# A change to a kernel

A Trainium2 kernel in raw Bass. Each change is traced through the code before it is run; then its result is given, and at the end why.

## The inputs

From the reference program:

~~~python
D_MODEL = 1024
BATCH = 1
SEQ = 256
DEPTH = 1
POOL_WIDTH = D_MODEL // 2
POOL_WINDOWS = (2, 4, 8, 16)
N_POOL_GROUPS = 4
POOL_GROUP = POOL_WIDTH // N_POOL_GROUPS
HEAD_DIM = 64
N_Q_HEADS = (D_MODEL // 2) // HEAD_DIM
N_KV_HEADS = N_Q_HEADS // 4
Q_PER_KV = N_Q_HEADS // N_KV_HEADS
ATTN_WIDTH = N_Q_HEADS * HEAD_DIM
KV_WIDTH = N_KV_HEADS * HEAD_DIM
WINDOW = 128
BLOCK = 128
N_BUCKETS = 32
MAX_DISTANCE = 128
N_EXPERTS = 32
TOP_K = 4
D_FF = D_MODEL
SWIGLU_LIMIT = 7.0
SWIGLU_ALPHA = 1.702
RMS_EPS = 1e-5
IN_WIDTH = POOL_WIDTH + ATTN_WIDTH + 2 * KV_WIDTH + 2 * D_MODEL
SPLITS = (POOL_WIDTH,
          POOL_WIDTH + ATTN_WIDTH,
          POOL_WIDTH + ATTN_WIDTH + KV_WIDTH,
          POOL_WIDTH + ATTN_WIDTH + 2 * KV_WIDTH,
          POOL_WIDTH + ATTN_WIDTH + 2 * KV_WIDTH + D_MODEL)
kernel_name = "hybrid_pool_swa_sink_moe"
_drawn_inputs = setup_inputs
def setup_inputs(seed: int = 0) -> dict:
    key = jax.random.key(seed)
    ks = jax.random.split(key, 20)
    f32 = jnp.float32
    n = lambda k, shape, s: jax.random.normal(k, shape, f32) * s
    return {
        "x": n(ks[0], (BATCH, SEQ, D_MODEL), 1.0),
        "norm1_g": 1.0 + n(ks[1], (DEPTH, D_MODEL), 0.02),
        "w_in": n(ks[2], (DEPTH, D_MODEL, IN_WIDTH), D_MODEL ** -0.5),
        "pool_w": n(ks[3], (DEPTH, N_POOL_GROUPS, POOL_GROUP, POOL_GROUP), POOL_GROUP ** -0.5),
        "pool_scale": 1.0 + n(ks[4], (DEPTH, POOL_WIDTH), 0.02),
        "w_pool_proj": n(ks[5], (DEPTH, POOL_WIDTH, D_MODEL), POOL_WIDTH ** -0.5),
        "sinks": n(ks[6], (DEPTH, N_Q_HEADS), 1.0),
        "w_attn_proj": n(ks[7], (DEPTH, ATTN_WIDTH, D_MODEL), ATTN_WIDTH ** -0.5),
        "w_out": n(ks[8], (DEPTH, D_MODEL, D_MODEL), D_MODEL ** -0.5),
        "norm2_g": 1.0 + n(ks[9], (DEPTH, D_MODEL), 0.02),
        "w_router": n(ks[10], (DEPTH, D_MODEL, N_EXPERTS), D_MODEL ** -0.5),
        "b_router": n(ks[11], (DEPTH, N_EXPERTS), 0.01),
        "w_up": n(ks[12], (DEPTH, N_EXPERTS, D_MODEL, 2 * D_FF), D_MODEL ** -0.5),
        "b_up": n(ks[13], (DEPTH, N_EXPERTS, 2 * D_FF), 0.01),
        "w_down": n(ks[14], (DEPTH, N_EXPERTS, D_FF, D_MODEL), D_FF ** -0.5),
        "b_down": n(ks[15], (DEPTH, N_EXPERTS, D_MODEL), 0.01),
        "rel_bias": n(ks[16], (N_BUCKETS, N_Q_HEADS), 0.5),
        "final_g": 1.0 + n(ks[17], (D_MODEL,), 0.02),
    }
def setup_inputs(seed=0):
    import zlib
    import numpy as np
    out = dict(_drawn_inputs(seed))
    spreads = {}
    factors = {'sinks': 2.829, 'b_up': 8.0, 'b_down': 8.0, 'final_g': 2.871}
    for name, (base, spread) in spreads.items():
        noise = np.random.default_rng([zlib.crc32(name.encode()), seed]).standard_normal(out[name].shape)
        drawn = base * np.exp(spread * noise) if base else spread * noise
        out[name] = __import__('jax').numpy.asarray(drawn.astype(out[name].dtype))
    for name, factor in factors.items():
        out[name] = (out[name] * factor).astype(out[name].dtype)
    return out
~~~

## The kernel

This version passes the check below. Parts that the changes do not touch are left out, as marked.

~~~python
import math
from contextlib import ExitStack
import numpy as np
import concourse.bass as bass
from concourse import mybir
F32 = mybir.dt.float32
I32 = mybir.dt.int32
ALU = mybir.AluOpType
ACT = mybir.ActivationFunctionType
AX = mybir.AxisListType
P = 128
D = 1024
SEQ = 256
TT = SEQ // P
KD = D // P
POOL_WIDTH = 512
POOL_WINDOWS = (2, 4, 8, 16)
NG = len(POOL_WINDOWS)
PAD = max(POOL_WINDOWS)
HEADS, KV_HEADS, HD = 8, 2, 64
ATTN_WIDTH = HEADS * HD
KW = ATTN_WIDTH // P
WINDOW = 128
N_BUCKETS, MAX_DISTANCE = 32, 128
MASKED = -1e30
E, TOP_K = 32, 4
LIMIT, ALPHA, EPS = 7.0, 1.702, 1e-5
SLOTS = P // 2
PASSES = E // 2
ROUNDS = SEQ // SLOTS - 1
LISTED = 16
NJ, CH = 4, 512
CF = CH // 2
UNRANKED = 1024.0
R = 10
SLOT = KD * CH
LANDED = 16
BIAS_PASS = 2
C_U, C_KV, C_Q, C_GP, W_POOL, C_GPA, W_ATTN, C_GA, C_GA2, W_OUT0, W_OUT1 = range(11)
MIXER_LOADS = 11
W_IN_LOAD = [C_U, C_Q, C_KV, C_GP, C_GPA, C_GA, C_GA2]
GATE_POOL_AT = POOL_WIDTH + ATTN_WIDTH + 2 * KV_HEADS * HD
GATE_ATTN_AT = GATE_POOL_AT + D
KK, MH = 4, 2
UP_LOADS = 2 * KK
LOADS = UP_LOADS + 2 * MH
EXPERTS_AT = MIXER_LOADS + 1
ALL_LOADS = EXPERTS_AT + PASSES * LOADS
FIRST, LAST = 0, PASSES - 1
IN_PARTS = ([(FIRST, LOADS - 2), (FIRST, LOADS - 1), (FIRST + 1, 0), (FIRST + 1, 1), (FIRST + 1, 2), (FIRST + 1, 3)]
            + [(LAST, load) for load in range(UP_LOADS - 2, LOADS)])
def in_pairs(g):
    return FIRST + 1 < g < LAST - 2
def up_place(g, kk, e):
    return 4 * (kk // 2) + 2 * e + kk % 2 if in_pairs(g) else 2 * kk + e
def down_place(g, m, e):
    return UP_LOADS + (2 * e + m if in_pairs(g) else 2 * m + e)
def down_row(g, i):
    return i % 2 if in_pairs(g) else (i - UP_LOADS) // 2
def up_row(g, i):
    return 2 * (i // 4) + i % 2 if in_pairs(g) else i // 2
def count_landed():
    loads = [len(range(slot, MIXER_LOADS, R)) for slot in range(R)]
    at = {}
# ... lines 65 to 75 left out
LANDED_AT, LANDED_LOADS = count_landed()
UNITS = ([(f"xT{m}", "act") for m in range(4)]
# ... lines 78 to 88 left out
UNIT = {name: n for n, (name, _) in enumerate(UNITS)}
def t5_bucket(dist):
    max_exact = N_BUCKETS // 2
    d = np.maximum(dist, 1).astype(np.float32)
    large = max_exact + (np.log(d / max_exact) / math.log(MAX_DISTANCE / max_exact)
                         * (N_BUCKETS - max_exact)).astype(np.int32)
    large = np.minimum(large, N_BUCKETS - 1)
    return np.where(dist < max_exact, dist, large).astype(np.int32)
def bucket_map():
    dist = 2 * WINDOW - 1 - np.arange(3 * WINDOW)
    inside = (dist >= 0) & (dist < WINDOW)
    rows = np.zeros((N_BUCKETS + 1, 3 * WINDOW), np.float32)
    rows[t5_bucket(np.clip(dist, 0, None))[inside], np.flatnonzero(inside)] = 1.0
    rows[N_BUCKETS, ~inside] = MASKED
    return rows
def hybrid_block_kernel(nc, x, norm1_g, w_in, pool_w, pool_scale, w_pool_proj, sinks, w_attn_proj,
# ... lines 105 to 109 left out
    skew = nc.dram_tensor("skew", [HEADS, 3 * WINDOW], F32, kind="Internal").ap()
    with ExitStack() as ctx:
        def sb(name, shape, dt=F32):
            return ctx.enter_context(nc.sbuf_tensor(name, shape, dt))
        def sem(name):
            return ctx.enter_context(nc.semaphore(name))
        ring = sb("ring", [P, R, SLOT])
        bank = [ctx.enter_context(nc.psum_tensor(f"bank{i}", [P, CH], F32)) for i in range(8)]
        acc = sb("acc", [P, TT, D])
# ... lines 119 to 124 left out
        m_buf = sb("m_buf", [P, 2 * D])
# ... lines 126 to 133 left out
        spreadT = u_buf[:, 4 * P:6 * P]
# ... lines 135 to 142 left out
        swi = sb("swi", [P, 3 * CF])
        glu, lin, sig = (swi[:, n * CF:(n + 1) * CF] for n in range(3))
        gate_buf = sb("gate_buf", [P, CF])
        gateT, gate4 = gate_buf[:, :], gate_buf[:, :].rearrange("p (t j e) -> p t j e", t=TT, j=NJ)
# ... lines 147 to 155 left out
        ones, before = row_buf[:, 0:P], row_buf[:, P:2 * P]
# ... lines 157 to 189 left out
        parts = y[:, 0:SEQ]
# ... lines 191 to 234 left out
        glu_ready, lin_ready = sem("glu_ready"), sem("lin_ready")
# ... lines 236 to 247 left out
        y0_copied, y1_copied = sem("y0_copied"), sem("y1_copied")
# ... lines 249 to 251 left out
        spreadT_done, spreadT_copied = sem("spreadT_done"), sem("spreadT_copied")
        scatter_done = sem("scatter_done")
        added = sem("added")
        scaled_ready, result0_ready, result1_ready = sem("scaled_ready"), sem("result0_ready"), sem("result1_ready")
        def emptied_at(name):
            if name == "rstd_rows":
                return hT_ready, KD
            if name.startswith("outT"):
                return x1T_ready, int(name[4:]) + 5
            if name == "squares":
                return std_ready, 2 * TT
            n = UNIT[name]
            by = UNITS[n][1]
            return emptied[by], sum(b == by for _, b in UNITS[:n + 1])
        def load_at(n):
            return full[n % R], LANDED * (n // R + 1)
        up_banks, down_banks, turn_bank, gather_bank = bank[0:4], bank[4:6], bank[6], bank[7]
        def scatter_bank(q, last):
            return bank[(6, 7, 4, 5)[q] if last else (6, 4, 5, 7)[q]]
        def gate_bufs(j, last):
            at = y if j % 2 and last else swi
            return [at[:, n * CF:(n + 1) * CF] for n in range(3)]
        def slot_of(load):
            return (EXPERTS_AT + load) % R
        block = ctx.enter_context(nc.Block())
        @block.sync
        def _(sp):
            def load_w_in(n, c):
                wide = min(CH, w_in_d.shape[1] - c * CH)
                sp.dma_start(ring[:, n % R, 0:KD * wide].rearrange("p (k n) -> p k n", k=KD),
                             w_in_d[:, c * CH:c * CH + wide].rearrange("(k p) n -> p k n", p=P)).then_inc(full[n % R], LANDED)
            def load_rows(n, src):
                sp.dma_start(ring[:, n % R, :].rearrange("p (k n) -> p k n", n=D),
                             src.rearrange("(k p) n -> p k n", p=P)).then_inc(full[n % R], LANDED)
            def load_expert(slot, load, pair):
                dst = ring[:, slot, :]
                if load < UP_LOADS:
                    kk, e = load // 2, load % 2
                    src = w_up_d[bass.ds(pair * 2 + e, 1)].rearrange("e (p k) n -> p (e k n)", p=P)
                    sp.dma_start(dst, src[:, kk * SLOT:(kk + 1) * SLOT]).then_inc(full[slot], LANDED)
                else:
                    m, e = (load - UP_LOADS) // 2, load % 2
                    src = w_down_d[bass.ds(pair * 2 + e, 1), m * CH:(m + 1) * CH, :].rearrange("e (p k) n -> p (e k n)", p=P)
                    sp.dma_start(dst, src).then_inc(full[slot], LANDED)
            def load_two(g, i):
                slot, e = slot_of(g * LOADS + i), (i // 2) % 2
                if i < UP_LOADS:
                    kk = 2 * (i // 4)
                    src = w_up_d[2 * g + e:2 * g + e + 1].rearrange("e (p k) n -> p (e k n)", p=P)[:, kk * SLOT:(kk + 2) * SLOT]
                else:
                    src = w_down_d[2 * g + e:2 * g + e + 1].rearrange("e (p k) n -> p (e k n)", p=P)
                sp.dma_start(ring[:, slot:slot + 2, :].rearrange("p s n -> p (s n)"), src).then_inc(full[slot], LANDED)
            def load_half(slot, g, load, h, landed):
                part = slice(h * SLOT // 2, (h + 1) * SLOT // 2)
                e = load % 2
                if load < UP_LOADS:
                    src = w_up_d[2 * g + e:2 * g + e + 1].rearrange("e (p k) n -> p (e k n)", p=P)
                    src = src[:, (load // 2) * SLOT:(load // 2 + 1) * SLOT]
                else:
                    m = (load - UP_LOADS) // 2
                    src = w_down_d[2 * g + e:2 * g + e + 1, m * CH:(m + 1) * CH, :].rearrange("e (p k) n -> p (e k n)", p=P)
                sp.dma_start(ring[:, slot, part], src[:, part]).then_inc(landed, 16)
            def load_tail(n):
                src = w_down_d[2 * LAST:2 * LAST + 2, CH:2 * CH, n * CH:(n + 1) * CH].rearrange("e (p k) n -> p e k n", p=P)
                dst = ring[:, slot_of(LAST * LOADS + LOADS - 2 + n), :].rearrange("p (e k n) -> p e k n", e=2, n=CH)
                parts = [slice(0, 4)] if n == 0 else [slice(0, 2), slice(2, 4)]
                for i, ks in enumerate(parts):
                    for e in range(2):
                        sp.dma_start(dst[:, e, ks, :], src[:, e, ks, :]).then_inc(tail_landed[n + i], 16)
# ... lines 321 to 340 left out
            def wait_freed(g, load):
                back = load - R
                if back < 0:
                    back, g = back + LOADS, g - 1
                m, kk = down_row(g, back), up_row(g, back)
                if back >= UP_LOADS:
                    sp.wait_ge(down_done, MH * g + m + 1)
                elif kk == KK - 1:
                    sp.wait_ge(cols_done, NJ * (g + 1))
                else:
                    sp.wait_ge(up_done, (KK - 1) * g + kk + 1)
# ... lines 352 to 413 left out
        def _(pool):
# ... lines 415 to 435 left out
            for step in range(NG):
# ... lines 437 to 441 left out
                nc.gpsimd.tensor_tensor(dst[:, step:NG, PAD:], src[:, step:NG, PAD:],
                                        src[:, step:NG, PAD - far:PAD + SEQ - far], ALU.add).then_inc(summed, 1)
                src = dst
            for t in range(TT):
# ... lines 446 to 449 left out
            for j in range(NJ):
                glu, lin, sig = gate_bufs(j, True)
                pool.wait_ge(gated_ready, LAST * NJ + (j + 1))
                pool.wait_ge(sigmoid_ready, LAST * NJ + (j + 1))
                nc.gpsimd.tensor_tensor(hid[:, j * CF:(j + 1) * CF], lin, sig, ALU.mult).then_inc(hid_ready, 1)
            pool.wait_ge(extra_ready, 1)
            extras = pool.value_load(n_extra[0:1, 0:1], min_val=0, max_val=LISTED)
            pool.wait_ge(fin_loaded, 16)
            for t in range(TT):
                pool.wait_ge(added, (extras + PASSES) * 4 + (t - 3))
                nc.gpsimd.tensor_tensor(result[:, t, 0:CH], acc[:, t, 0:CH], fin_g[:, 0:CH], ALU.mult).then_inc(scaled_ready, 1)
        @block.scalar
        def _(act):
# ... lines 463 to 466 left out
            def link(ins):
                steps[0] += 1
                ins.then_inc(act_step, 1)
                act.wait_ge(act_step, steps[0])
# ... lines 471 to 477 left out
            for m in range(4):
                act.wait_ge(unit_done, UNIT[f"xT{m}"] + 1)
                nc.scalar.copy(xT[:, 2 * m:2 * m + 2, :].rearrange("p k t -> p (k t)"), bank[UNIT[f"xT{m}"] % 8][:, :]).then_inc(emptied["act"], 1)
            act.dma_start(pwt, pool_w[0].rearrange("g c d -> c g d")).then_inc(pw_loaded, 16)
            act.dma_start(snk, sinks[0].partition_broadcast(P)).then_inc(sinks_loaded, 16)
            act.dma_start(w_rt, w_router[0].rearrange("(k p) e -> p k e", p=P)).then_inc(router_loaded, 16)
            act.dma_start(b_rt[:, :], b_router[0].partition_broadcast(P)).then_inc(router_loaded, 16)
            act.dma_start(g2, norm2_g[0].rearrange("(k p) -> p k", p=P), allow_slow_non_contiguous=True).then_inc(g2_loaded, 16)
            act.dma_start(psc, pool_scale[0].rearrange("(k p) -> p k", p=P), allow_slow_non_contiguous=True).then_inc(psc_loaded, 16)
            act.dma_start(g2x[:, :], norm2_g[0].rearrange("(p k) -> p k", p=P)).then_inc(g2x_loaded, 16)
            for i in range(2):
# ... lines 489 to 506 left out
            def gate_sigmoid(n):
                u = UNIT[gates[n]]
                act.wait_ge(unit_done, u + 1)
                if n >= 2:
                    act.wait_ge(*emptied_at(gates[n - 2]))
                nc.scalar.activation(swi[:, (n % 2) * CF:(n % 2 + 1) * CF], bank[u % 8][:, 0:SEQ],
                                     ACT.Sigmoid).then_inc(sig_ready, 1)
            for c in range(KD - 1):
                gate_sigmoid(c)
            for i in range(1, 6, 2):
# ... lines 517 to 519 left out
                dst = dst.rearrange("p h k q -> p (h k q)") if i < 4 else dst.rearrange("p h q -> p (h q)")
                nc.scalar.copy(dst, bank[u % 8][:, :]).then_inc(emptied["act"], 1)
            for c in range(KD - 1, 2 * KD):
                gate_sigmoid(c)
            act.wait_ge(unit_done, UNIT[f"gate_attn{KD - 1}"] + 1)
            nc.scalar.copy(x1T[:, KD // 2:KD, :], xT[:, KD // 2:KD, :]).then_inc(xT_moved, 1)
            link(nc.scalar.activation(warm, eps, ACT.Sqrt))
            for c in range(KD):
# ... lines 528 to 539 left out
                nc.scalar.activation(x1r[:, t, :].rearrange("p (k c q) -> p k c q", k=KD, c=KD)[:, :, 4 * half:4 * half + 4, :],
                                     bank[UNIT[f"back{j}"] % 8][:, :].rearrange("p (c k q) -> p k c q", c=4, k=KD), ACT.Copy,
                                     scale=rstd[:, t:t + 1]).then_inc(emptied["act"], 1)
            link(nc.scalar.activation(warm, eps, ACT.Exp))
            for j in range(NJ):
                act.dma_start(bdn[j * E:(j + 1) * E, :], b_down[0][:, j * CF:(j + 1) * CF]).then_inc(bdn_loaded, 16)
            act.wait_ge(centred, 1)
            nc.scalar.activation(expd, dist_max, ACT.Exp).then_inc(expd_ready, 1)
            link(nc.scalar.activation(warm, eps, ACT.Sigmoid))
            def copy_spreadT(g):
                act.wait_ge(spreadT_done, g + 1)
                nc.scalar.copy(spreadT, down_banks[0][:, 0:SEQ]).then_inc(spreadT_copied, 1)
            def copy_hidT(g, m):
                act.wait_ge(hidT_done, g * MH + (m + 1))
                nc.scalar.copy(hidT[:, 4 * m:4 * m + 4, :].rearrange("p k s -> p (k s)"), turn_bank[:, :]).then_inc(hidT_copied, 1)
            def act_pass(g, biased=False, last=False):
                copy_spreadT(g)
                if biased:
                    act.wait_ge(gateT_done, 1)
                    nc.scalar.copy(gateT, down_banks[1][:, 0:SEQ]).then_inc(gateT_copied, 1)
                for j in range(NJ):
                    glu, lin, sig = gate_bufs(j, last)
                    act.wait_ge(glu_ready, g * NJ + (j + 1))
                    nc.scalar.activation(sig, glu, ACT.Sigmoid, scale=ALPHA).then_inc(sigmoid_ready, 1)
                for m in range(MH):
                    copy_hidT(g, m)
                act.wait_ge(down0_done, g + 1)
                nc.scalar.copy(y[:, 0:CH], down_banks[0][:, :]).then_inc(y0_copied, 1)
            for g in range(PASSES):
                act_pass(g, biased=(g == BIAS_PASS), last=(g == LAST))
# ... lines 570 to 577 left out
            for n in range(2):
                for t in range(TT):
                    act.wait_ge(added, (extras + PASSES) * 4 + (2 * n + t - 3))
                    link(nc.scalar.activation(squares[:, t, n * CH:(n + 1) * CH], acc[:, t, n * CH:(n + 1) * CH], ACT.Square,
                                              accum_out=ss_half[:, t, n:n + 1]))
# ... lines 583 to 596 left out
        def _(pe):
            def begin(name):
                n = UNIT[name]
                if n >= 8:
                    pe.wait_ge(*emptied_at(UNITS[n - 8][0]))
                return bank[n % 8]
            def keep_warm(b, n):
                for _ in range(n):
                    nc.tensor.matmul(b[:, 0:P], ident[:, :], ident[:, :], start=True, stop=True)
            pe.wait_ge(consts, 4)
            keep_warm(bank[UNIT["u1"]], 4)
            pe.wait_ge(g1_loaded, 16)
            nc.tensor.matmul(bank[UNIT["u0"]][:, 0:KD], g1_rows, ident[0:KD, 0:KD], start=True, stop=True).then_inc(g1_turned, 1)
            keep_warm(bank[UNIT["u1"]], 4)
            bs = [begin(f"xT{m}") for m in range(4)]
# ... lines 612 to 625 left out
            b = begin("bias_rows")
            nc.tensor.matmul(b[0:HEADS, 0:3 * WINDOW], rel, bmap, start=True, stop=True).then_inc(unit_done, 1)
            def chunk(n, wide=CH):
                return ring[:, n % R, 0:KD * wide].rearrange("p (k n) -> p k n", k=KD)
            def project(dst, w, c, rhs, kn):
                for k in range(kn):
                    ins = nc.tensor.matmul(dst, w[:, k, c * P:(c + 1) * P], rhs[:, k, :], start=(k == 0), stop=(k == kn - 1))
                return ins
# ... lines 634 to 669 left out
            for blk, keys, groups in ((1, 2 * WINDOW, ((0, 1, 2, 3), (4, 5, 6, 7))), (0, WINDOW, (tuple(range(8)),))):
                for n, hs in enumerate(groups):
                    bs = [begin(f"scores{blk}_{2 * n + odd}") for odd in range(2)]
                    for at, h in enumerate(hs):
# ... lines 674 to 677 left out
                        if at >= len(hs) - 2:
                            ins.then_inc(unit_done, 1)
            def gated(kind, at, w_load, rhs, channels, rhs_ready):
                for c in channels:
                    n = W_IN_LOAD[(at + c * P) // CH]
                    pe.wait_ge(*load_at(n))
                    wide = CH if n != C_GA2 else CH // 2
                    b = begin(f"{kind}{c}")
                    project(b[:, 0:SEQ], chunk(n, wide), (at + c * P) % CH // P, hT, KD)
                    if c == 0:
                        pe.wait_ge(*load_at(w_load))
                        pe.wait_ge(*emptied_at(rhs_ready))
                    w = ring[:, w_load % R, :].rearrange("p (k n) -> p k n", n=D)
                    project(b[:, SEQ:2 * SEQ], w, c, rhs, KW).then_inc(unit_done, 1)
# ... lines 692 to 721 left out
            def out_part(c, k):
                w = ring[:, (W_OUT0 + k // 4) % R, :].rearrange("p (k n) -> p k n", n=D)
                return nc.tensor.matmul(outs[c % 4][:, (c // 4) * SEQ:(c // 4 + 1) * SEQ], w[:, k % 4, c * P:(c + 1) * P], mixedT[:, k, :],
                                        start=(k == 0 and c < 4), stop=(k == KD - 1), skip_group_check=True)
# ... lines 726 to 732 left out
            def logits_parts(half):
                pe.wait_ge(x1T_ready, 4 * half + 4)
                for j in range(NJ):
                    ins = nc.tensor.matmul(logit_bank[j * E:(j + 1) * E, 0:SEQ], w_rt[:, 4 * half + j, :], x1T[:, 4 * half + j, :],
                                           start=(half == 0), stop=(half == 1), skip_group_check=True)
                return ins
            def add_logits():
                pe.wait_ge(parts_copied, 1)
                for t in range(TT):
                    ins = nc.tensor.matmul(logit_bank[:, SEQ + t * E:SEQ + (t + 1) * E], parts[:, t * P:(t + 1) * P], ident_e[:, :],
                                           start=True, stop=True)
                return ins
            def squares_part(src, first):
                for t in range(TT):
                    ins = nc.tensor.matmul(square_bank[:, t:t + 1], src[:, t, :], ones[:, 0:1],
                                           start=(first and t == 0), stop=not first, skip_group_check=True)
                return ins
            def turn_back(j, ks):
                t, half = j % 2, j // 2
                for k in ks:
                    ins = nc.tensor.matmul(bank[UNIT[f"back{j}"] % 8][:, k * P:(k + 1) * P],
                                           x1T[:, 4 * half + k, t * P:(t + 1) * P], deal, start=True, stop=True)
                return ins
# ... lines 756 to 772 left out
            pe.wait_ge(x1sq_ready, KD)
            squares_part(x1sq[1], False).then_inc(unit_done, 2)
            add_logits().then_inc(logits_done, 1)
            turn_back(0, [1, 2, 3]).then_inc(unit_done, 1)
# ... lines 777 to 783 left out
            nc.tensor.matmul(b[:, E:2 * E], ones, chosen[:, 0, :], start=True, stop=False)
            nc.tensor.matmul(b[:, E:2 * E], before, chosen[:, 1, :], start=False, stop=True).then_inc(unit_done, 1)
            b = begin("served")
            nc.tensor.matmul(b[:, 0:E], ones, chosen[:, 0, :], start=True, stop=False)
            nc.tensor.matmul(b[:, 0:E], ones, chosen[:, 1, :], start=False, stop=True).then_inc(unit_done, 1)
            def gather(g, lo, hi, b, done):
                pe.wait_ge(pick_ready, g + 1)
                for k in range(lo, hi):
                    for t in range(TT):
                        ins = nc.tensor.matmul(b[:, (k - lo) * P:(k - lo + 1) * P], x1r[:, t, k * P:(k + 1) * P],
                                               pick[:, t, :], start=(t == 0), stop=(t == TT - 1))
                ins.then_inc(done, 1)
            def turn_spread(g):
                pe.wait_ge(spread_ready, g + 1)
                for t in range(TT):
                    ins = nc.tensor.transpose(down_banks[0][:, t * P:(t + 1) * P], spread[:, t, :], ident[:, :])
                ins.then_inc(spreadT_done, 1)
            def turn_gate():
                pe.wait_ge(gate4_ready, 1)
                for t in range(TT):
                    ins = nc.tensor.transpose(down_banks[1][:, t * P:(t + 1) * P], gate4[:, t].rearrange("p j e -> p (j e)"), ident[:, :])
                ins.then_inc(gateT_done, 1)
            def down_bias(t):
                for j in range(NJ):
                    ins = nc.tensor.matmul(bank[4 + j][:, t * CF:(t + 1) * CF], gateT[j * E:(j + 1) * E, t * P:(t + 1) * P], bdn[j * E:(j + 1) * E, :],
                                           start=True, stop=True)
                ins.then_inc(bias_done, 1)
            def up_bias(g):
                pe.wait_ge(rows_ready, g + 1)
                for j in range(NJ):
                    nc.tensor.matmul(up_banks[j][:, :], row_buf[j * E:(j + 1) * E, 0:P], bup[j * E:(j + 1) * E, :], start=True,
                                     stop=False, skip_group_check=True)
            def turn_hid(g, m, pairs):
                pe.wait_ge(hid_ready, g * NJ + (NJ if pairs else 2 * (m + 1)))
                if m >= 1:
                    pe.wait_ge(hidT_copied, g * MH + m)
                for c in range(4):
                    part = hid[:, 4 * m + c::KD] if pairs else hid[:, m * CH + c:(m + 1) * CH:4]
                    ins = nc.tensor.transpose(turn_bank[:, c * P:(c + 1) * P], part, ident[:, :])
                ins.then_inc(hidT_done, 1)
            def scatter(g, q, last=False, parts=1):
                t, n = q % 2, q // 2
                for i in range(parts):
                    part = slice(i * CH // parts, (i + 1) * CH // parts)
                    if t == 0:
                        pe.wait_ge(*((y0_copied, g + 1) if n == 0 else (y1_copied, 2 * g + (2 if parts == 1 else i + 1))))
                    ins = nc.tensor.matmul(scatter_bank(q, last)[:, part], spreadT[:, t * P:(t + 1) * P],
                                           y[:, n * CH + part.start:n * CH + part.stop], start=True, stop=True)
                ins.then_inc(scatter_done, 1)
            def finish_pass_before(g):
                pe.wait_ge(xg_copied, g * 2 + 1)
                gather(g, 4, 8, gather_bank, gather_done)
                for q in range(4):
                    if q == 3:
                        pe.wait_ge(xg_copied, g * 2 + 2)
                    scatter(g - 1, q)
            def pe_pass(g, slot_load, following, split=False, first=False, second=False, pairs=False, biased=False, later=False):
                def up(k, j, w):
                    for e in range(2):
                        ins = nc.tensor.matmul(up_banks[j][e * SLOTS:(e + 1) * SLOTS, :], xgT[:, k, e * SLOTS:(e + 1) * SLOTS],
                                               w[e].rearrange("p (k n) -> p k n", k=2)[:, k % 2, j * CH:(j + 1) * CH],
                                               start=False, stop=(k == KD - 1), skip_group_check=True)
                    return ins
                for kk in range(KK):
                    if split and kk == KK - 1 or second and kk <= 1:
                        w = [ring[:, slot_of(g * LOADS + 2 * kk + e), :] for e in range(2)]
                    else:
# ... lines 851 to 853 left out
                            pe.wait_ge(begun_copied, 1)
                        if kk == 1:
                            pe.wait_ge(xg_copied, 1)
                        if kk == 2:
                            turn_spread(g)
                            pe.wait_ge(xg_copied, 2)
                    elif kk % 2 == 0:
                        pe.wait_ge(xg_copied, g * 2 + (kk // 2 + 1))
                    if not first and kk == 2:
                        pe.wait_ge(added, g * 4)
                        turn_spread(g)
                    if biased and kk == 2:
                        turn_gate()
                    if biased and kk == 3:
                        pe.wait_ge(bdn_loaded, 16 * NJ)
                        pe.wait_ge(spreadT_copied, g + 1)
                        pe.wait_ge(gateT_copied, 1)
                        for t in range(TT):
                            down_bias(t)
# ... lines 873 to 896 left out
                    else:
                        for j in range(NJ):
                            for k in (2 * kk, 2 * kk + 1):
                                ins = up(k, j, w)
                            ins.then_inc(cols_done, 1)
                if biased:
                    pe.wait_ge(bias_added, 2)
                if following and pairs:
                    gather(g + 1, 0, 4, gather_bank, gather_done)
                turn_hid(g, 0, pairs)
                if following and not pairs:
                    gather(g + 1, 0, 4, gather_bank, gather_done)
                if split:
                    keep_warm(gather_bank, 5)
                    turn_hid(g, 1, pairs)
                pe.wait_ge(hidT_copied, g * MH + 1)
                pe.wait_ge(spreadT_copied, g + 1)
                def down(k, n, w):
                    for e in range(2):
                        ins = nc.tensor.matmul(down_banks[n][e * SLOTS:(e + 1) * SLOTS, :], hidT[:, k, e * SLOTS:(e + 1) * SLOTS], w[e],
                                               start=(k == 0), stop=(k == KD - 1), skip_group_check=True)
                    return ins
                if split:
                    w = [ring[:, slot_of(g * LOADS + UP_LOADS + e), :].rearrange("p (k n) -> p k n", k=4) for e in range(2)]
                else:
# ... lines 922 to 933 left out
                if split:
                    last = [ring[:, slot_of(g * LOADS + LOADS - 2 + n), :].rearrange("p (e k n) -> p e k n", e=2, n=CH) for n in range(2)]
                    pe.wait_ge(tail_landed[0], 32)
                    for k in range(4, 8):
                        ins = down(k, 0, [last[0][:, e, k % 4, :] for e in range(2)])
                    ins.then_inc(down0_done, 1)
                    pe.wait_ge(tail_landed[1], 32)
                    for k in (4, 5):
                        down(k, 1, [last[1][:, e, k % 4, :] for e in range(2)])
                    for q in (0, 1):
                        scatter(g, q, last=True)
                    pe.wait_ge(tail_landed[2], 32)
                    for k in (6, 7):
                        ins = down(k, 1, [last[1][:, e, k % 4, :] for e in range(2)])
                    ins.then_inc(down_done, 1)
                    for q in (2, 3):
                        scatter(g, q, last=True, parts=2)
                else:
                    if first:
                        for h in range(2):
                            pe.wait_ge(early_landed[h], 32)
                        w = [ring[:, slot_of(LOADS - 2 + e), :].rearrange("p (k n) -> p k n", k=4) for e in range(2)]
                    else:
                        w = [slot_load(UP_LOADS + 2 + e).rearrange("p (k n) -> p k n", k=4) for e in range(2)]
                    for n in range(2):
# ... lines 959 to 968 left out
            gather(0, 0, 2, gather_bank, begun)
            pe.wait_ge(bup_loaded, 16 * NJ)
            up_bias(0)
            def main_load(g):
                def slot_load(load):
                    place, row = (up_place, load // 2) if load < UP_LOADS else (down_place, (load - UP_LOADS) // 2)
                    i = place(g, row, load % 2)
                    slot, loads = LANDED_AT[g, i]
                    pe.wait_ge(full[slot], LANDED * loads)
                    return ring[:, slot_of(g * LOADS + i), :]
                return slot_load
# ... lines 980 to 985 left out
            with pe.If(extras > 0):
                with pe.Fori(0, extras) as t:
                    def slot_load(load):
                        slot = extra_slots[load]
                        landed = LANDED_LOADS[slot]
                        pe.wait_ge(full[slot], t * (LANDED * extra_slots.count(slot))
                                   + LANDED * (landed + extra_slots[:load + 1].count(slot)))
                        return ring[:, slot, :]
                    pe.wait_ge(added, (t + PASSES) * 4)
                    gather(t + PASSES, 0, 4, gather_bank, gather_done)
                    gather(t + PASSES, 4, 8, turn_bank, gather_done)
# ... lines 997 to 1001 left out
        def _(dve):
            steps = [0]
            def link(ins):
                steps[0] += 1
                ins.then_inc(dve_step, 1)
                dve.wait_ge(dve_step, steps[0])
            def unit(name):
                dve.wait_ge(unit_done, UNIT[name] + 1)
                return bank[UNIT[name] % 8]
            def empties(ins):
                ins.then_inc(emptied["dve"], 1)
            def invert_std(t, first):
                dve.wait_ge(std_ready, first + t + 1)
                nc.vector.reciprocal(rstd[:, t:t + 1], std[:, t:t + 1]).then_inc(rstd_ready, 1)
# ... lines 1016 to 1079 left out
            def gated(kind, c, n):
                b = unit(f"{kind}{c}")
                dve.wait_ge(sig_ready, n + 1)
                s = swi[:, (n % 2) * CF:(n % 2 + 1) * CF]
                if kind == "gate_pool":
                    empties(nc.vector.tensor_tensor(mixedT[:, c, :], s, b[:, SEQ:2 * SEQ], ALU.mult))
                else:
                    if c >= 1:
                        dve.wait_ge(mixed_ready, c)
                    empties(nc.vector.tensor_tensor(swi[:, 2 * CF:3 * CF], s, b[:, SEQ:2 * SEQ], ALU.mult))
                    dve.wait_ge(*emptied_at(f"{kind}{c}"))
                    nc.vector.tensor_tensor(mixedT[:, c, :], mixedT[:, c, :], swi[:, 2 * CF:3 * CF], ALU.add).then_inc(mixed_ready, 1)
            for c in range(KD - 1):
                gated("gate_pool", c, c)
# ... lines 1094 to 1112 left out
            for c in range(KD):
# ... lines 1114 to 1116 left out
                else:
                    dve.wait_ge(unit_done, UNIT[f"outT{c - 4}"] + 1)
                nc.vector.tensor_tensor(x1T[:, c, :], x1T[:, c, :], b[:, (c // 4) * SEQ:(c // 4 + 1) * SEQ], ALU.add).then_inc(x1T_ready, 1)
                if 1 <= c < KD - 1:
                    dve.wait_ge(x1sq_ready, c + 1)
                    if c >= 2:
                        dve.wait_ge(x1sq_added, c - 1)
                    nc.vector.tensor_tensor(sq_sum, sq_sum, x1sq[c % 2], ALU.add).then_inc(x1sq_added, 1)
            dve.wait_ge(consts, 9)
            b = bank[UNIT["logits"] % 8]
            dve.wait_ge(parts_done, 1)
            nc.vector.tensor_copy(parts, b[:, 0:SEQ]).then_inc(parts_copied, 1)
            dve.wait_ge(std_ready, 2 * TT)
            nc.vector.reciprocal(rstd[:, 0:TT], std[:, 0:TT]).then_inc(rstd_ready, TT)
# ... lines 1131 to 1149 left out
            link(ins)
            nc.vector.tensor_tensor(chosen, above, equal, ALU.add).then_inc(chosen_ready, 1)
            nc.vector.tensor_tensor(dist_max, logits, top[:, :, 0:1].broadcast_to([P, TT, E]), ALU.subtract).then_inc(centred, 1)
            dve.wait_ge(chosen_ready, 1)
# ... lines 1154 to 1159 left out
            def build_pick(pair):
                ids4 = ids[:, :].unsqueeze(1).unsqueeze(1).broadcast_to([P, TT, 2, SLOTS])
                two = bass.ds(pair * 2, 2)
                nc.vector.tensor_tensor(pick4, ids4, rank[:, :, two].unsqueeze(3).broadcast_to([P, TT, 2, SLOTS]),
                                        ALU.is_equal).then_inc(pick_ready, 1)
            def build_spread(g, pair):
                two = bass.ds(pair * 2, 2)
                dve.wait_ge(pick_ready, g + 1)
                nc.vector.tensor_tensor(spread4, pick4, gate[:, :, two].unsqueeze(3).broadcast_to([P, TT, 2, SLOTS]),
                                        ALU.mult).then_inc(spread_ready, 1)
            def build_rows(pair):
                nc.vector.tensor_copy(rows, ident_e[:, bass.ds(pair * 2, 2)].unsqueeze(2).broadcast_to([P, 2, SLOTS])).then_inc(rows_ready, 1)
            def scale_xg(lo, hi, b):
                return nc.vector.tensor_tensor(xgT[:, lo:hi, :], b[:, 0:(hi - lo) * P].rearrange("p (k s) -> p k s", k=hi - lo),
                                               g2x[:, lo:hi].unsqueeze(2).broadcast_to([P, hi - lo, P]), ALU.mult)
            def copy_xg(g, n, b):
                dve.wait_ge(gather_done, g * 2 + (n + 1))
                scale_xg(4 * n, 4 * n + 4, b).then_inc(xg_copied, 1)
            def add(q, last=False):
                t, n = q % 2, q // 2
                nc.vector.tensor_tensor(acc[:, t, n * CH:(n + 1) * CH], acc[:, t, n * CH:(n + 1) * CH],
                                        scatter_bank(q, last)[:, :], ALU.add).then_inc(added, 1)
            def add_bias(t):
                dve.wait_ge(bias_done, TT)
                for j in range(NJ):
                    ins = nc.vector.tensor_tensor(acc[:, t, j * CF:(j + 1) * CF], acc[:, t, j * CF:(j + 1) * CF],
                                                  bank[4 + j][:, t * CF:(t + 1) * CF], ALU.add)
                ins.then_inc(bias_added, 1)
            def prepare(g):
                build_pick(g + 1)
                dve.wait_ge(up_done, KK - 1 if g == FIRST else g * (KK - 1) + 1)
                build_rows(g + 1)
                dve.wait_ge(spreadT_done, g + 1)
                build_spread(g + 1, g + 1)
            def dve_pass(g, following, last=False):
                for j in range(NJ):
                    glu, lin, sig = gate_bufs(j, last)
                    sets = 2 if last else 1
                    dve.wait_ge(cols_done, g * NJ + (j + 1))
                    if j >= sets:
                        dve.wait_ge(hid_ready, g * NJ + (j + 1 - sets))
                    pairs = up_banks[j][:, :].rearrange("p (f two) -> p f two", two=2)
                    nc.vector.tensor_scalar(glu, pairs[:, :, 0], LIMIT, None, ALU.min).then_inc(glu_ready, 1)
                    nc.vector.tensor_scalar(lin, pairs[:, :, 1], -LIMIT, LIMIT, ALU.max, ALU.min).then_inc(lin_ready, 1)
                    dve.wait_ge(lin_ready, g * NJ + (j + 1))
                    nc.vector.scalar_tensor_tensor(lin, lin, 1.0, glu, ALU.add, ALU.mult).then_inc(gated_ready, 1)
                    if last:
                        continue
                    dve.wait_ge(gated_ready, g * NJ + (j + 1))
                    dve.wait_ge(sigmoid_ready, g * NJ + (j + 1))
                    nc.vector.tensor_tensor(hid[:, j * CF:(j + 1) * CF], lin, sig, ALU.mult).then_inc(hid_ready, 1)
                if following:
                    copy_xg(g + 1, 0, gather_bank)
                def copy_y1():
                    dve.wait_ge(down_done, g * MH + MH)
                    for i in range(2):
                        part = slice(i * CF, (i + 1) * CF)
                        nc.vector.tensor_copy(y[:, CH + part.start:CH + part.stop], down_banks[1][:, part]).then_inc(y1_copied, 1)
                if not last:
                    copy_y1()
                if following:
                    copy_xg(g + 1, 1, gather_bank)
                for q in range(4):
                    if last and q == 2:
                        copy_y1()
                    dve.wait_ge(scatter_done, g * 4 + (q + 1))
                    add(q, last)
            build_pick(0)
            dve.wait_ge(g2x_loaded, 16)
            empties(nc.vector.tensor_copy(served[:, :], unit("served")[:, 0:E]))
            build_rows(0)
            dve.wait_ge(begun, 1)
            scale_xg(0, 2, gather_bank).then_inc(begun_copied, 1)
            dve.wait_ge(expd_ready, 1)
            link(nc.vector.tensor_tensor(expd, expd, chosen, ALU.mult))
# ... lines 1235 to 1237 left out
            dve.wait_ge(gates_ready, 1)
            nc.vector.tensor_copy(gate4, gate[:, :, :].unsqueeze(2).broadcast_to([P, TT, NJ, E])).then_inc(gate4_ready, 1)
            dve.wait_ge(gather_done, 1)
            scale_xg(2, 4, turn_bank).then_inc(xg_copied, 1)
# ... lines 1242 to 1277 left out
            with dve.If(extras > 0):
                with dve.Fori(0, extras) as t:
                    pair = dve.value_load(x_pair[0:1, bass.ds(t, 1)], min_val=0, max_val=PASSES - 1)
                    nc.vector.tensor_scalar(ids[:, :], ids0[:, :], x_off[:, bass.ds(t, 1)], None, ALU.add).then_inc(ids_ready, 1)
                    dve.wait_ge(ids_ready, t + 1)
                    build_pick(pair)
# ... lines 1284 to 1296 left out
_INS = ["x", "norm1_g", "w_in", "pool_w", "pool_scale", "w_pool_proj", "sinks", "w_attn_proj", "w_out", "norm2_g",
        "w_router", "b_router", "w_up", "b_up", "w_down", "b_down", "rel_bias", "final_g"]
def kernel(**inputs):
# ... lines 1300 to 1303 left out
    for name in _INS:
        a = np.ascontiguousarray(inputs[name])
        arrays[f"in_{name}"] = a
        args.append(nc.dram_tensor(f"in_{name}", a.shape, mybir.dt.from_np(a.dtype), kind="ExternalInput").ap())
    arrays["in_buckets"] = bucket_map()
    args.append(nc.dram_tensor("in_buckets", arrays["in_buckets"].shape, F32, kind="ExternalInput").ap())
    out = nc.dram_tensor("out", (1, SEQ, D), F32, kind="ExternalOutput").ap()
# ... lines 1311 to 1314 left out
~~~

## The check

Each version is built for the chip and then run in the instruction-level simulator with its race detector on. The run must end, and the outputs must be finite and agree with the reference within bounds. A version can fail by a data race, a semaphore race, a deadlock, NaN or inf, wrong values, a read of memory that it has not written, or a refusal by the build. The simulator fills memory that was never written with NaN and refuses most reads of bytes that still belong to an earlier tile.

## Change 1, to the kernel above

~~~diff
--- before.py
+++ after.py
@@ -269,8 +269,10 @@
         def scatter_bank(q, last):
             return bank[(6, 7, 4, 5)[q] if last else (6, 4, 5, 7)[q]]
         def gate_bufs(j, last):
-            at = y if j % 2 and last else swi
+            at = m_buf if j % 2 and last else swi
             return [at[:, n * CF:(n + 1) * CF] for n in range(3)]
+        def spreadT_of(last):
+            return gateT if last else spreadT
         def slot_of(load):
             return (EXPERTS_AT + load) % R
         block = ctx.enter_context(nc.Block())
@@ -546,14 +548,14 @@
             act.wait_ge(centred, 1)
             nc.scalar.activation(expd, dist_max, ACT.Exp).then_inc(expd_ready, 1)
             link(nc.scalar.activation(warm, eps, ACT.Sigmoid))
-            def copy_spreadT(g):
+            def copy_spreadT(g, last=False):
                 act.wait_ge(spreadT_done, g + 1)
-                nc.scalar.copy(spreadT, down_banks[0][:, 0:SEQ]).then_inc(spreadT_copied, 1)
+                nc.scalar.copy(spreadT_of(last), down_banks[0][:, 0:SEQ]).then_inc(spreadT_copied, 1)
             def copy_hidT(g, m):
                 act.wait_ge(hidT_done, g * MH + (m + 1))
                 nc.scalar.copy(hidT[:, 4 * m:4 * m + 4, :].rearrange("p k s -> p (k s)"), turn_bank[:, :]).then_inc(hidT_copied, 1)
             def act_pass(g, biased=False, last=False):
-                copy_spreadT(g)
+                copy_spreadT(g, last)
                 if biased:
                     act.wait_ge(gateT_done, 1)
                     nc.scalar.copy(gateT, down_banks[1][:, 0:SEQ]).then_inc(gateT_copied, 1)
@@ -821,23 +823,27 @@
                     part = hid[:, 4 * m + c::KD] if pairs else hid[:, m * CH + c:(m + 1) * CH:4]
                     ins = nc.tensor.transpose(turn_bank[:, c * P:(c + 1) * P], part, ident[:, :])
                 ins.then_inc(hidT_done, 1)
-            def scatter(g, q, last=False, parts=1):
+            def scatter(g, q, last=False, parts=1, late=False):
                 t, n = q % 2, q // 2
                 for i in range(parts):
                     part = slice(i * CH // parts, (i + 1) * CH // parts)
                     if t == 0:
                         pe.wait_ge(*((y0_copied, g + 1) if n == 0 else (y1_copied, 2 * g + (2 if parts == 1 else i + 1))))
-                    ins = nc.tensor.matmul(scatter_bank(q, last)[:, part], spreadT[:, t * P:(t + 1) * P],
+                    to = up_banks[q] if late else scatter_bank(q, last)
+                    ins = nc.tensor.matmul(to[:, part], spreadT_of(last)[:, t * P:(t + 1) * P],
                                            y[:, n * CH + part.start:n * CH + part.stop], start=True, stop=True)
                 ins.then_inc(scatter_done, 1)
             def finish_pass_before(g):
                 pe.wait_ge(xg_copied, g * 2 + 1)
                 gather(g, 4, 8, gather_bank, gather_done)
-                for q in range(4):
+                for q in range(4 if g < LAST else 0):
                     if q == 3:
                         pe.wait_ge(xg_copied, g * 2 + 2)
                     scatter(g - 1, q)
             def pe_pass(g, slot_load, following, split=False, first=False, second=False, pairs=False, biased=False, later=False):
+                def scatter_late(g, q):
+                    pe.wait_ge(lin_ready, g * NJ + q + 1)
+                    scatter(g - 1, q, late=True)
                 def up(k, j, w):
                     for e in range(2):
                         ins = nc.tensor.matmul(up_banks[j][e * SLOTS:(e + 1) * SLOTS, :], xgT[:, k, e * SLOTS:(e + 1) * SLOTS],
@@ -860,7 +866,7 @@
                     elif kk % 2 == 0:
                         pe.wait_ge(xg_copied, g * 2 + (kk // 2 + 1))
                     if not first and kk == 2:
-                        pe.wait_ge(added, g * 4)
+                        pe.wait_ge(*((y0_copied, g) if split else (added, g * 4)))
                         turn_spread(g)
                     if biased and kk == 2:
                         turn_gate()
@@ -903,12 +909,16 @@
                     pe.wait_ge(bias_added, 2)
                 if following and pairs:
                     gather(g + 1, 0, 4, gather_bank, gather_done)
+                if split:
+                    scatter_late(g, 0)
                 turn_hid(g, 0, pairs)
                 if following and not pairs:
                     gather(g + 1, 0, 4, gather_bank, gather_done)
                 if split:
-                    keep_warm(gather_bank, 5)
+                    scatter_late(g, 1)
+                    scatter_late(g, 2)
                     turn_hid(g, 1, pairs)
+                    scatter_late(g, 3)
                 pe.wait_ge(hidT_copied, g * MH + 1)
                 pe.wait_ge(spreadT_copied, g + 1)
                 def down(k, n, w):
@@ -940,12 +950,12 @@
                     pe.wait_ge(tail_landed[1], 32)
                     for k in (4, 5):
                         down(k, 1, [last[1][:, e, k % 4, :] for e in range(2)])
-                    for q in (0, 1):
-                        scatter(g, q, last=True)
                     pe.wait_ge(tail_landed[2], 32)
                     for k in (6, 7):
                         ins = down(k, 1, [last[1][:, e, k % 4, :] for e in range(2)])
                     ins.then_inc(down_done, 1)
+                    for q in (0, 1):
+                        scatter(g, q, last=True)
                     for q in (2, 3):
                         scatter(g, q, last=True, parts=2)
                 else:
@@ -1175,10 +1185,10 @@
             def copy_xg(g, n, b):
                 dve.wait_ge(gather_done, g * 2 + (n + 1))
                 scale_xg(4 * n, 4 * n + 4, b).then_inc(xg_copied, 1)
-            def add(q, last=False):
+            def add(q, last=False, late=False):
                 t, n = q % 2, q // 2
                 nc.vector.tensor_tensor(acc[:, t, n * CH:(n + 1) * CH], acc[:, t, n * CH:(n + 1) * CH],
-                                        scatter_bank(q, last)[:, :], ALU.add).then_inc(added, 1)
+                                        (up_banks[q] if late else scatter_bank(q, last))[:, :], ALU.add).then_inc(added, 1)
             def add_bias(t):
                 dve.wait_ge(bias_done, TT)
                 for j in range(NJ):
@@ -1215,13 +1225,16 @@
                     for i in range(2):
                         part = slice(i * CF, (i + 1) * CF)
                         nc.vector.tensor_copy(y[:, CH + part.start:CH + part.stop], down_banks[1][:, part]).then_inc(y1_copied, 1)
-                if not last:
-                    copy_y1()
+                if last:
+                    for q in range(4):
+                        dve.wait_ge(scatter_done, (g - 1) * 4 + (q + 1))
+                        add(q, late=True)
+                copy_y1()
                 if following:
                     copy_xg(g + 1, 1, gather_bank)
+                if following and g + 1 == LAST:
+                    return
                 for q in range(4):
-                    if last and q == 2:
-                        copy_y1()
                     dve.wait_ge(scatter_done, g * 4 + (q + 1))
                     add(q, last)
             build_pick(0)
~~~

### Trace

1. The hunks, in order:
   - `gate_bufs`: in the last pass odd j uses `m_buf[:, 0:768]` instead of `y`. `spreadT_of(last)` picks `gateT`.
   - `copy_spreadT`: pass 15 writes `gateT`.
   - `scatter`: `late` targets `up_banks[q]`; lhsT becomes `spreadT_of(last)`.
   - `finish_pass_before(15)`: no scatters, and its q==3 wait goes.
   - `scatter_late`: waits on `lin_ready`, then scatters pass g-1.
   - `turn_spread` in pass 15: waits `y0_copied >= 15` instead of `added >= 60`.
   - Late scatters go around the two `turn_hid` calls; `keep_warm(gather_bank, 5)` goes.
   - Last scatters 0 and 1 move after the final `down`.
   - DVE: pass 14 returns before its adds; pass 15 adds four late banks, then runs `copy_y1`, then its own four adds.

2. Semaphore counts. Passes 0 to 13 add 56 each to `scatter_done` and `added`. Pass 14's four scatters are now issued inside PE pass 15, so `scatter_done` reaches 57 to 60. DVE waits `(g - 1) * 4 + (q + 1)` = 57 to 60 and raises `added` to 60. The last four make 61 to 64. The Pool wait at 16*4-3 = 61 for t=0 still means the first add of pass 15, and the scalar engine's waits at 61 to 64 keep their meaning. No total changes.

3. Can PE and DVE lock in pass 15? PE `scatter_late(15, 0)` waits `lin_ready >= 61`, raised by DVE at j=0 after `cols_done` 61. It also waits `y0_copied >= 15`, from pass 14. `turn_hid(15, 0)` needs `hid_ready` 62 if not pairs; `in_pairs(15)` is false. Pool supplies it from `gated_ready` and `sigmoid_ready`. Then q=1 waits 62, and q=2 waits 63 with `y1_copied >= 30`. DVE pass 14 runs `copy_y1` before the early return, so 30 arrives. At j=2 DVE waits `hid_ready >= 61` and at j=3 `>= 62`, both Pool work needing no late scatter. The late adds come after the j loop, when all four `lin_ready` values exist. No cycle in the printed lines.

4. DVE's `copy_y1` in pass 15 waits `down_done >= 32`. PE reaches that without a further DVE event: `down` needs `hidT_copied` and `spreadT_copied >= 16`, both scalar engine work, and the tail loads. Previously scatters 0 and 1 stood before k=6,7; now they stand after and wait `y0_copied >= 16`, which follows `down0_done`. q=2 then waits `y1_copied` 31 and 32. The order is consistent.

5. Are the up banks free for the late scatter? DVE reads `up_banks[j]` in the glu operation and then the lin operation. The Trainium skill's PSUM page says VectorE's queue is strict FIFO and that an engine-attached increment fires on completion, so `lin_ready` at 60+q+1 covers both reads. `scalar_tensor_tensor` reads SBUF only. The matmul into bank q is single with `start=True, stop=True`, so the bits left by the up group are cleared. DVE may then be reading another bank; no same-bank pair is open.

6. Bank 4 in pass 15. The old `added >= 60` protected scatter q=1 of pass 14, which used bank 4. That scatter no longer goes there. What remains is the y0 copy of pass 14 reading bank 4, and `y0_copied >= 15` closes it. Pass 13's add from bank 4 lies behind pass 14's own `added >= 56`. The scalar copy to `gateT` then precedes `down` through `spreadT_copied >= 16`.

7. Bank 5: `down(k, 1)` of pass 15 overwrites what DVE read in pass 14's `copy_y1`. The wait `y1_copied >= 30` in late scatter q=2 stands before `down` in PE order. This holds.

8. Bank 6: does `turn_hid(15, 0)` overwrite the second hidT copy of pass 14? It used to follow scatter and add there. The scalar engine issues `copy_hidT(14, 1)` before the y0 copy, whose `y0_copied` 15 PE has waited for; FIFO order closes that. Scatter 13's use of bank 6 was added by 56. Later, last scatter q=0 writes bank 6 after `y0_copied >= 16`, again behind both hidT copies.

9. Bank 7: the removed q==3 wait was `xg_copied >= 32`. At kk=2 the printed `elif kk % 2 == 0` still waits 30+2 = 32, before any late scatter. The removed `keep_warm` drops a writer. Last q=1 into bank 7 is behind that wait.

10. `y` lifetime. Pass 14's halves are read by the four late scatters. The scalar y0 overwrite waits `down0_done >= 16`, raised by a matmul issued after all four; the skill's TensorE page says matmuls complete in program order. The DVE y1 overwrite waits 32, later still. The old gate buffers inside `y` would have clobbered it, and the new `gate_bufs` moves them out.

11. `spreadT` lifetime. Pass 14's values are read late with `last=False`, so under `spreadT`. Pass 15 writes `gateT`, 256 fp32 columns, the same size. The last printed reader of `gateT` is `down_bias` in pass 2, earlier on PE than `spreadT_done` 16. Final scatters pass `last=True` and read `gateT`. Extra passes use the default and `spreadT`; they wait `added >= 64` before starting.

12. `m_buf` in pass 15: shape 2048 columns, 768 used. glu, lin and sig are written by DVE and the scalar engine before Pool reads lin and sig under the same `gate_bufs(j, True)`. Reuse at j=3 waits `hid_ready >= 62`, which follows Pool's read and, through `sigmoid_ready`, the scalar read. What other names alias `m_buf` stands in left-out lines. Its 2*D columns fit the mixer's `mixedT` or the final `squares`; the first would be dead by pass 15, and the second is written after `added` 61. No printed line shows a live tenant.

13. Skipped adds at pass 14: does another printed line need `added >= 60` before the late adds? Only the `kk == 2` wait, now replaced for `split`. Part of `pe_pass` is left out and not judged. In `dve_pass`, `following and g + 1 == LAST` acts only at 14.

14. Summation order into `acc` stays pass 14 then pass 15 on one queue, with disjoint q slices, so values do not move. Weighing: no certain fault is found. The riskiest new access is the late scatter into `up_banks[q]`, closed by `pe.wait_ge(lin_ready, g * NJ + q + 1)`; the remaining doubt is a hidden alias of `m_buf`. The forecast is a pass.

Verdict before the run: it passes the check (chance of passing: 80 in 100).

### Result

The version failed with a data race.

~~~text
RaceCondition: Single-core race (core 0)
READ(acc) without proper synchronization with prior op WRITE(acc) which is DVE instruction #566, but this READ is only synchronized with DVE instructions through #565.
Prior Instruction I-5674 : DVE TensorTensor wait:S[scatter_done]>=57 out=[dt.float32@acc_set:[[2048, 128], [1, 512]]] in=[dt.float32@acc_set:[[2048, 128], [1, 512]], dt.float32@bank0_set:[[512, 128], [1, 512]]] op=AluOpType.add  update:S[added]++1
Current Instruction I-5685 : DVE TensorTensor wait:S[scatter_done]>=61 out=[dt.float32@acc_set:[[2048, 128], [1, 512]]] in=[dt.float32@acc_set:[[2048, 128], [1, 512]], dt.float32@bank6_set:[[512, 128], [1, 512]]] op=AluOpType.add  update:S[added]++1
~~~

## Trying a fix

The reader is pass 15's own `add(0, last)`: it waits `scatter_done` 61 and reads bank 6 and `acc`. The writer is the late add of q=0, which waits 57, reads bank 0 and writes the same 512 columns of `acc`. It is DVE instruction #566; the reader is ordered only through #565. Formerly PE waited `added >= 60` before pass 15's `turn_spread`, so `scatter_done` 61 carried pass 14's adds back to DVE. The change's `y0_copied` wait drops that path, and none of PE's waits in the printed lines before its scatters for `scatter_done` 61 and 62 covers a late add. Queue order alone does not make the read safe. The slices of q=0 and q=1 pair up this way, 57 and 58 with 61 and 62; for q=2 and q=3 PE's waits on `y1_copied` 31 and 32 follow the late adds. A DVE wait on `added >= 60` after the late adds supplies the order for both without holding the matmuls back.

~~~diff
--- before.py
+++ after.py
@@ -1230,4 +1230,5 @@
                         dve.wait_ge(scatter_done, (g - 1) * 4 + (q + 1))
                         add(q, late=True)
+                    dve.wait_ge(added, g * 4)
                 copy_y1()
                 if following:
~~~

The wait asks for 60, exactly what passes 0 to 14 have raised, and the next increments, 61 to 64, follow it on DVE. The late adds need only scatters that PE issues before `down`, so no cycle forms. The pass 13 to 14 pairs keep PE's `added >= 56`. No count changes. A hidden tenant of `m_buf`, or a wait in left-out lines, could still show; that risk seems small. Chance of passing: 87 in 100.

The patched version passed the check.

The run confirms that a wait for 60 on `added` orders all four pairs of adds and that no count changed; the patched version was not run on a chip. The patch cures the ordering fault and keeps the late scatters. Standing before `copy_y1()`, it also holds those two copies until the late adds complete, which the `acc` pairs do not need. Through `y1_copied` it can thereby hold the last two scatters as well, so the try's "without holding the matmuls back" was too strong. `m_buf` raised no complaint in this run.

## Why change 1 failed

The deciding rule comes from the message and the Trainium skill's VectorE page: queue order alone does not make a same-engine read-after-write safe on VectorE. Before the change, `pe.wait_ge(added, g * 4)` protected these adds by way of PE.

That page also measured on trn2 that one intervening DVE op removes the staleness. Here at least five stand between: three late adds and two `copy_y1` copies. Harm on a chip is therefore unlikely (not run), and on that measurement only the checker objects.

The trace in hindsight. Step 14 failed: "Summation order into `acc` stays pass 14 then pass 15 on one queue". It took DVE issue order as enough for a read of `acc` after a write, which the message shows it is not for the checker. It did not ask how the last add of a slice learns that the late add of the same slice has completed.

Step 6 asked what the old `added >= 60` protected and named only bank 4. Step 13 asked what else needs `added >= 60` and looked for other waits on that value, not for accesses ordered through it.

The printed diff showed it: the `pe.wait_ge(added, g * 4)` hunk, then DVE's waits of 57 to 60, `down_done` 32 and 61 to 64. Tracing `scatter_done` 61 back through PE gives `y0_copied` 16, `down0_done`, hid and `lin_ready`, with no `added` from the late adds. Step 12's doubt about `m_buf` was not what the first run reported, and the patched version passed with that hunk in place.

To carry over. When a change drops or replaces a cross-engine wait, list every pair that the wait ordered indirectly, including two accumulations into one buffer by the same VectorE queue, and check that each is still ordered, by a chain of waits or an explicit drain; add one where none remains.
